# A change to a kernel

A Trainium2 kernel in raw Bass. Each change is traced through the code before it is run; then its result is given, and at the end why.

## The inputs

From the reference program:

~~~python
D_MODEL = 1024
BATCH = 1
SEQ = 256
DEPTH = 1
RWKV_WIDTH = D_MODEL // 2
RWKV_HEAD = 64
RWKV_HEADS = RWKV_WIDTH // RWKV_HEAD
DECAY_RANK = 64
AAA_RANK = 64
GATE_RANK = 128
RWKV_SPLITS = (RWKV_WIDTH, 2 * RWKV_WIDTH, 3 * RWKV_WIDTH,
               3 * RWKV_WIDTH + DECAY_RANK, 3 * RWKV_WIDTH + DECAY_RANK + AAA_RANK)
N_RWKV_COLS = 3 * RWKV_WIDTH + DECAY_RANK + AAA_RANK + GATE_RANK
LNX_EPS = 64e-5
S5_WIDTH = D_MODEL // 2
S5_GROUP = 16
S5_GROUPS = S5_WIDTH // S5_GROUP
S5_STATE = 64
STEP_MIN = 1e-3
STEP_MAX = 1e-1
N_IN_COLS = N_RWKV_COLS + S5_WIDTH + 2 * D_MODEL
D_FF = 256 * ((8 * D_MODEL // 3 + 255) // 256)
CONV_WIDTH = 3
NORM_EPS = 1e-6
DEPTH_2 = 2
CTX_LEN = 256
GRID_W = 64
GLA_HEADS = 4
GLA_KEY = D_MODEL // 2
GLA_VAL = D_MODEL
GLA_DK = GLA_KEY // GLA_HEADS
GLA_DV = GLA_VAL // GLA_HEADS
GLA_GATE_RANK = 16
GLA_TAU = 16.0
GLA_CHUNK = 64
MLA_HEADS = D_MODEL // 128
MLA_Q_RANK = 3 * D_MODEL // 8
MLA_KV_RANK = D_MODEL // 4
MLA_NOPE = 128
def setup_inputs(seed=0):
    out = dict(first_inputs(seed))
    for name, value in second_inputs(seed + 1).items():
        if name != "x":
            out[name + "_2"] = value
    return out
def setup_inputs(seed=0):
    import zlib
    import numpy as np
    out = dict(_drawn_inputs(seed))
    spreads = {}
    factors = {'b_gate': 8.0,
     'rwkv_w2': 8.0,
     'rwkv_lnx_b': 4.528,
     's5_a_re': 8.0,
     's5_b_glu': 8.0,
     'ffn_conv_b': 3.477,
     'ctx_2': 8.0,
     'c_ctx_2': 8.0,
     'b_ada_2': 6.305,
     'b_in_2': 8.0,
     'gla_wa_f_2': 8.0,
     'gla_ba_f_2': 44.443,
     'gla_wa_b_2': 8.0,
     'gla_ba_b_2': 33.67,
     'gla_norm_g_2': 8.0,
     'mla_q_norm_2': 8.0,
     'mla_kv_norm_2': 8.0,
     'mla_wuq_2': 8.0,
     'mla_wukv_2': 6.327,
     'mla_wo_2': 6.447,
     'conv_dw_2': 2.856,
     'conv_db_2': 8.0,
     'conv_ln_g_2': 35.404,
     'conv_ln_b_2': 64.0,
     'ffn_db_2': 8.0}
    for name, (base, spread) in spreads.items():
        noise = np.random.default_rng([zlib.crc32(name.encode()), seed]).standard_normal(out[name].shape)
        drawn = base * np.exp(spread * noise) if base else spread * noise
        out[name] = __import__('jax').numpy.asarray(drawn.astype(out[name].dtype))
    for name, factor in factors.items():
        out[name] = (out[name] * factor).astype(out[name].dtype)
    return out
~~~

## The kernel

This version passes the check below. Parts that the changes do not touch are left out, as marked.

~~~python
from contextlib import ExitStack
import numpy as np
import concourse.bass as bass
from concourse import mybir
P = 128
F32 = mybir.dt.float32
U32 = mybir.dt.uint32
ALU = mybir.AluOpType
ACT = mybir.ActivationFunctionType
AX_X = mybir.AxisListType.X
D = 1024
DT = D // P
TX = 256
# ... lines 14 to 26 left out
LAYERS = 2
# ... lines 28 to 31 left out
ALPHA = (2.0 * LAYERS) ** 0.25
CW = 31
CPAD = (CW - 1) // 2
# ... lines 35 to 149 left out
class Ffn:
# ... lines 151 to 157 left out
    def cols(self, c):
# ... lines 159 to 171 left out
    def before(self, key, back=1):
# ... lines 173 to 176 left out
        self.sem, self.table, self.n = sem, table, 0
    def step(self, name=None):
        self.n += 1
        if name is not None:
            self.table[name] = (self.sem, self.n)
        return 1
def build(nc, t_in, out, known):
    table, stream, slab_last, job_of, slab_at = {}, [], {}, {}, {}
    ctx = ExitStack()
    with ctx:
# ... lines 187 to 189 left out
        sem = lambda n: ctx.enter_context(nc.semaphore(n))
        vector_steps, scalar_steps, pool_steps = sem("vector_steps"), sem("scalar_steps"), sem("pool_steps")
# ... lines 192 to 218 left out
        X = alloc(DT, 512)
        eps_col = alloc(4)
# ... lines 221 to 224 left out
        def pc(key, i=0, n=1):
            c = PCOL[(key, i)] if (key, i) in PCOL else PCOL[key + (i,)]
            return par[:, c:c + n]
        pe = act = ve = po = None
        names = dict(loaded, V=vector_steps, A=scalar_steps, G=pool_steps, T=tensor_jobs)
        T, A, V, G = (Steps(x, table) for x in "TAVG")
        def step_of(step):
            if not known:
                return tensor_jobs, 1
            return names[known[step][0]], known[step][1]
        def at(step):
            return step_of(step)[1]
# ... lines 237 to 285 left out
        ph = alloc(9, 2, S5_TILES)
# ... lines 287 to 317 left out
        gl = alloc(2, 2, 512)
# ... lines 319 to 322 left out
        E = alloc(GH, 9, P)
# ... lines 324 to 334 left out
        lsg = E.rearrange("p a b c -> p (a b c)")
# ... lines 336 to 364 left out
        hc = lambda m: conv_slot[m + 2].rearrange("p (a b) -> p a b", b=TX + 2 * CPAD)
        acc = lambda m: conv_slot[m][:, 0:512]
# ... lines 367 to 412 left out
        def open_job(key, hold=False):
# ... lines 414 to 494 left out
            part_product(b, a11, src(0, 0), True).then_inc(tensor_jobs, T.step(("job", (key, "P1"))))
# ... lines 496 to 501 left out
            part_product(c, sums[0], turn(0), True).then_inc(tensor_jobs, T.step(("job", (key, "P5"))))
            pe.wait_ge(vector_steps, at(("S2", key)))
            pe.wait_ge(scalar_steps, at(("P1", key)))
            part_product(b, sums[1], turn(1), False).then_inc(tensor_jobs, T.step(("job", (key, "P6"))))
            a = open_job((key, "a"))[:, 0:hn]
            part_product(a, a12, src(1, 0), True).then_inc(tensor_jobs, T.step(("job", (key, "a"))))
            pe.wait_ge(vector_steps, at(("S3", key)))
            pe.wait_ge(scalar_steps, at(("P6", key)))
            part_product(b, a21, turn(2), False).then_inc(tensor_jobs, T.step(("job", (key, "P7"))))
            pe.wait_ge(vector_steps, at(("S4", key)))
            pe.wait_ge(scalar_steps, at(("P5", key)))
            part_product(c, sums[2], src(1, 1), False).then_inc(tensor_jobs, T.step(("job", (key, "c"))))
# ... lines 514 to 531 left out
            act.wait_ge(tensor_jobs, at(("job", (key, name))))
# ... lines 533 to 537 left out
            act.wait_ge(tensor_jobs, at(("job", (key, "b"))))
# ... lines 539 to 546 left out
            ve.wait_ge(tensor_jobs, at(("job", (key, "a"))))
# ... lines 548 to 551 left out
            ve.wait_ge(tensor_jobs, at(("job", (key, "c"))))
# ... lines 553 to 562 left out
        def t_pair(g, key, s, name, l, c1, c2, ready=None, first=False, product=part_product):
# ... lines 564 to 570 left out
            product(b, a11, src(0, 0), True).then_inc(tensor_jobs, T.step(("job", (key, "P1"))))
# ... lines 572 to 577 left out
            product(c, sums[0], turn(0), True).then_inc(tensor_jobs, T.step(("job", (key, "P5"))))
            pe.wait_ge(vector_steps, at(("S2", key)))
            pe.wait_ge(scalar_steps, at(("P1", key)))
            product(b, sums[1], turn(1), False).then_inc(tensor_jobs, T.step(("job", (key, "P6"))))
            a = open_job((key, "a"))[:, 0:hn]
            product(a, a12, src(1, 0), True).then_inc(tensor_jobs, T.step(("job", (key, "a"))))
            pe.wait_ge(vector_steps, at(("S3", key)))
            pe.wait_ge(scalar_steps, at(("P6", key)))
            product(b, a21, turn(2), False).then_inc(tensor_jobs, T.step(("job", (key, "P7"))))
            pe.wait_ge(vector_steps, at(("S4", key)))
            pe.wait_ge(scalar_steps, at(("P5", key)))
            product(c, sums[2], src(1, 1), False).then_inc(tensor_jobs, T.step(("job", (key, "c"))))
# ... lines 590 to 606 left out
        def a_pair_part(g, key, i, scale=1.0, bias=None):
            name, bk, read = UP_PARTS[i]
            old = g.before(key)
            act.wait_ge(tensor_jobs, at(("job", (key, name))))
# ... lines 611 to 619 left out
        def v_pair_parts(g, key, dst, scale=1.0, view=lambda x: x, then=None):
# ... lines 621 to 626 left out
                    ve.wait_ge(tensor_jobs, at(("job", (key, job))))
# ... lines 628 to 661 left out
                        ins.then_inc(tensor_jobs, T.step(("job", (f.tag, "dn", p, bk))))
# ... lines 663 to 677 left out
        def v_down_parts(f, p, dst, store=None, first_done=None):
# ... lines 679 to 686 left out
                ve.wait_ge(tensor_jobs, at(("job", key)))
                return bank(key)[:, x * f.hn:(x + 1) * f.hn]
            def done(bk):
# ... lines 690 to 715 left out
        def project(key, name, l, ms, kt, rhs, n, ready=None):
# ... lines 717 to 735 left out
                        ins.then_inc(tensor_jobs, T.step(("job", key)) if j < len(jobs_) - 1 else close_job(key))
        def bank(key):
            return ps[:, job_of[key], :]
        def ones_sum(key, src, kt, n, stat="ones"):
# ... lines 740 to 749 left out
        def both_tables():
            act.add_instruction(mybir.InstLoadActFuncSet(name=nc.get_next_instruction_name(), engine=mybir.EngineType.Activation, act_func_set_id=LN_EXP_SET))
        def a_rstd(tag):
            both_tables()
            act.wait_ge(tensor_jobs, at(("job", (tag, "ms"))))
# ... lines 755 to 767 left out
        def v_norm(tag, src, dst, gain, resid=None):
# ... lines 769 to 784 left out
        def t_gate1(j):
            c = NRW + RW + 2 * j * P
            project(("g", j), "w_in", 0, [c, c + P], DT, lambda k: h[:, k, :], TX)
# ... lines 788 to 790 left out
                act.wait_ge(tensor_jobs, at(("job", (which, j))))
                act.copy(dst, bank((which, j)).rearrange("p (a b) -> p a b", b=TX)).then_inc(scalar_steps, A.step(("free", (which, j))))
        def a_gate1(j):
            act.wait_ge(tensor_jobs, at(("job", ("g", j))))
            for e in range(2):
                act.activation(gates[:, 2 * j + e, :], bank(("g", j))[:, e * TX:(e + 1) * TX], ACT.Sigmoid,
                                      bias=pc("b_gate", 2 * j + e)).then_inc(scalar_steps, A.step(("free", ("g", j)) if e else None))
# ... lines 798 to 805 left out
        def a_prep():
# ... lines 807 to 811 left out
                    act.wait_ge(tensor_jobs, at(("job", (n, j))))
# ... lines 813 to 816 left out
                act.wait_ge(tensor_jobs, at(("job", ("zg", j))))
# ... lines 818 to 820 left out
            both_tables()
            act.wait_ge(vector_steps, at("kkmax"))
            act.activation(r4["tA"], r4["tA"], ACT.Ln).then_inc(scalar_steps, A.step())
            act.wait_ge(scalar_steps, A.n)
            act.activation(r4["tA"], r4["tA"], ACT.Exp, scale=-0.5).then_inc(scalar_steps, A.step("kknorm"))
            act.wait_ge(vector_steps, at("cum"))
            act.activation(r4["e1"], r4["cum"], ACT.Exp, scale=-LOG_DECAY).then_inc(scalar_steps, A.step("e1"))
            act.activation(r4["e3"], r4["cum"], ACT.Exp, scale=LOG_DECAY).then_inc(scalar_steps, A.step("e3"))
            act.wait_ge(vector_steps, at("cumprev"))
            act.wait_ge(tensor_jobs, at(("job", ("ss", 1))))
            act.activation(r4["e2"], r4["lw"], ACT.Exp, scale=-LOG_DECAY).then_inc(scalar_steps, A.step("e2"))
            a_gate1(7)
        def t_prep(fill):
            fill[0]()
            pe.wait_ge(scalar_steps, at("tw"))
            pe.wait_ge(loaded["rows1"], at("loaded_rows1"))
            for j in range(2):
                o = open_job(("zw", j))
                for e in range(2):
                    m = 2 * j + e
                    ins = pe.matmul(o[:, e * TX:(e + 1) * TX], rows1[0:64, m * P:(m + 1) * P], tw[0:64, :], start=True, stop=True)
                ins.then_inc(tensor_jobs, close_job(("zw", j)))
            for j in range(2):
                o = open_job(("za", j))
                for e in range(2):
                    m = 2 * j + e
                    ins = pe.matmul(o[:, e * TX:(e + 1) * TX], rows1[64:128, m * P:(m + 1) * P], rk[64:128, 12, :], start=True, stop=True)
                ins.then_inc(tensor_jobs, close_job(("za", j)))
            pe.wait_ge(scalar_steps, at("sg"))
            for j in range(2):
                o = open_job(("zg", j))
                for e in range(2):
                    m = 2 * j + e
                    ins = pe.matmul(o[:, e * TX:(e + 1) * TX], rows1[:, 512 + m * P:512 + (m + 1) * P], sg, start=True, stop=True)
                ins.then_inc(tensor_jobs, close_job(("zg", j)))
            fill[1]()
            pe.wait_ge(scalar_steps, at("kksq"))
            for j in range(2):
                o = open_job(("ss", j))
                ins = pe.matmul(o, C["blk64"], flat(r4["e2"])[:, j * 512:(j + 1) * 512], start=True, stop=True)
                ins.then_inc(tensor_jobs, close_job(("ss", j)))
            fill[2]()
            pe.wait_ge(vector_steps, at("rkp"))
            for j in range(2):
                o = open_job(("bo", j))
                ins = pe.matmul(o, C["blk64"], flat(r4["tB"])[:, j * 512:(j + 1) * 512], start=True, stop=True)
                ins.then_inc(tensor_jobs, close_job(("bo", j)))
# ... lines 868 to 882 left out
                ve.wait_ge(tensor_jobs, at(("job", ("ss", j))))
# ... lines 884 to 912 left out
                ve.wait_ge(tensor_jobs, at(("job", ("bo", j))))
# ... lines 914 to 933 left out
                    act.wait_ge(tensor_jobs, at(("job", ("tr", n, tt))))
# ... lines 935 to 961 left out
                    ve.wait_ge(tensor_jobs, at(("job", ("gr", n, e))))
# ... lines 963 to 995 left out
            act.wait_ge(tensor_jobs, at(("job", ("ch", s, e))))
# ... lines 997 to 1000 left out
            ve.wait_ge(tensor_jobs, at(("job", ("ch", s, e))))
# ... lines 1002 to 1004 left out
                ve.tensor_tensor(flat(mats(e, res)), flat(mats(e, res)), o, ALU.add).then_inc(vector_steps, V.step(("free", ("ch", s, e))))
# ... lines 1006 to 1039 left out
                act.wait_ge(tensor_jobs, at(("job", ("w", e))))
# ... lines 1041 to 1044 left out
                act.wait_ge(tensor_jobs, at(("job", ("tat", q))))
# ... lines 1046 to 1050 left out
                act.wait_ge(tensor_jobs, at(("job", ("u0", e))))
# ... lines 1052 to 1104 left out
                    ve.wait_ge(tensor_jobs, at(("job", ("us", c))))
# ... lines 1106 to 1108 left out
                    ve.wait_ge(tensor_jobs, at(("job", ("su", c))))
# ... lines 1110 to 1120 left out
                act.wait_ge(tensor_jobs, at(("job", ("y", c))))
# ... lines 1122 to 1126 left out
                act.wait_ge(tensor_jobs, at(("job", ("yv", j))))
# ... lines 1128 to 1144 left out
                ve.wait_ge(tensor_jobs, at(("job", ("ym", j))))
# ... lines 1146 to 1173 left out
                ve.tensor_scalar(s["t0"], s["th"], 0.5, add, ALU.mult, ALU.add).then_inc(vector_steps, V.step())
# ... lines 1175 to 1186 left out
            ve.tensor_scalar(s["t0"], s["em"], -1.0, 1.0, ALU.mult, ALU.add).then_inc(vector_steps, V.step())
# ... lines 1188 to 1194 left out
            ve.tensor_tensor(s["t0"], s["s"], s["s"], ALU.mult).then_inc(vector_steps, V.step())
# ... lines 1196 to 1215 left out
            ve.tensor_tensor(s["t0"], s["t1"], ai, ALU.mult).then_inc(vector_steps, V.step())
# ... lines 1217 to 1246 left out
                ve.tensor_tensor(s["t0"], ph[:, k, 0, :], ph[:, k, 0, :], ALU.mult).then_inc(vector_steps, V.step())
# ... lines 1248 to 1253 left out
                ve.tensor_tensor(ph[:, k + 1, 0, :], s["t0"], s["t1"], ALU.subtract).then_inc(vector_steps, V.step("rot"))
# ... lines 1255 to 1283 left out
                act.wait_ge(tensor_jobs, at(("job", ("bt", g))))
# ... lines 1285 to 1290 left out
            ve.wait_ge(tensor_jobs, at(("job", ("bu", s))))
# ... lines 1292 to 1294 left out
            ve.tensor_tensor(fwd2, bu, sin, ALU.mult).then_inc(vector_steps, V.step(("free", ("bu", s))))
# ... lines 1296 to 1304 left out
                ve.wait_ge(tensor_jobs, at(("job", ("ys", s // 4 - 1))))
# ... lines 1306 to 1319 left out
            ve.wait_ge(tensor_jobs, at(("job", ("ys", m))))
# ... lines 1321 to 1333 left out
                act.wait_ge(tensor_jobs, at(("job", ("gl", j))))
# ... lines 1335 to 1365 left out
                ve.wait_ge(tensor_jobs, at(("job", ("bs", j))))
# ... lines 1367 to 1490 left out
        def more_ada(n=1):
            for _ in range(n):
                t_ada(ada_done[0] // ADA, ada_done[0] % ADA)
                ada_done[0] += 1
# ... lines 1495 to 1516 left out
        def a_mod(l, part, n, ready):
            act.wait_ge(vector_steps, at(("mod", l)))
            for k in range(DT):
                act.wait_ge(*step_of(ready(k)))
                for c in range(n // TX):
                    act.activation(H[:, k, c * TX:(c + 1) * TX], X[:, k, c * TX:(c + 1) * TX], ACT.Identity,
# ... lines 1523 to 1526 left out
        def t_gla_in(l, n):
# ... lines 1528 to 1531 left out
            for m in range(0, 4, 2):
                if n == 512:
                    t_pair(g, ("qp", l, m), s, "w_in_2", l, IN0["q"] + m * P, IN0["q"] + (m + 1) * P)
# ... lines 1535 to 1541 stand in the diff
            return a.rearrange("p (a b) -> p a b", b=P)
        def a_gla_in(l, n):
            g = in_pairs[l]
            for m in range(2):
                act.wait_ge(tensor_jobs, at(("job", ("k", l, m))))
                if m == 0:
                    act.wait_ge(vector_steps, at(("b2_free", l)))
                act.activation(kT[:, m, :], bank(("k", l, m)), ACT.Identity, bias=pc(("b_in", l, "k"), m)).then_inc(scalar_steps, A.step(("free", ("k", l, m))))
            key, b = ("kp", l, 2), [pc(("b_in", l, "k"), m) for m in (2, 3)]
            for i, bias in enumerate((b[0], None, b[0], b[1])):
# ... lines 1552 to 1557 left out
            if n == 512:
# ... lines 1559 to 1567 stand in the diff
                    a_pair_part(g, key, i)
                act.wait_ge(tensor_jobs, at(("job", (key, "b"))))
                act.copy(vt[:, 0:2, (2 * j + 1) * P:(2 * j + 2) * P], token_pairs(bank((key, "b"))[:, 0:TX])).then_inc(scalar_steps, A.step(("free", (key, "b"))))
        def v_gla_in(l, n):
# ... lines 1572 to 1595 left out
            ve.wait_ge(*step_of("loaded_rowsl%d" % l))
            for j in range(4):
# ... lines 1598 to 1602 left out
                cols = slice(2 * j * P, (2 * j + 2) * P)
                ve.tensor_tensor(vt[:, :, cols], vt[:, :, cols], v_bias[:, cols].unsqueeze(1).to_broadcast([P, 4, 2 * P]), ALU.add).then_inc(vector_steps, V.step())
# ... lines 1605 to 1612 left out
        def t_gate2(l, ph):
            tiles = dict(phases(l))[ph]
            pe.wait_ge(scalar_steps, at(("free", ("lr", l))))
            pe.wait_ge(*step_of("loaded_rowsl%d" % l))
            for d in range(2):
                for i, tt in enumerate(tiles):
                    o = open_job(("gz", l, ph, d, i))
                    p0 = 32 * d
                    ins = pe.matmul(o, lr[p0:p0 + 17, tt * P:(tt + 1) * P], rowsl[p0:p0 + 17, :], start=True, stop=True)
# ... lines 1622 to 1627 stand in the diff
            if ph == "c" and l > 0:
                act.wait_ge(vector_steps, at(("b2_free", l)))
            js = [(d, i) for d in range(2) for i in range(2)]
            for n, (d, i) in enumerate(js):
                act.wait_ge(tensor_jobs, at(("job", ("gz", l, ph, d, i))))
                act.activation(tq[n], bank(("gz", l, ph, d, i)), ACT.Abs).then_inc(scalar_steps, A.step())
                act.activation(gl[:, d, i, :], bank(("gz", l, ph, d, i)), ACT.Relu, scale=-1.0).then_inc(scalar_steps, A.step(("free", ("gz", l, ph, d, i))))
            if between is not None:
                between()
            both_tables()
            act.wait_ge(scalar_steps, A.n)
            act.activation(lsg_, lsg_, ACT.Exp, scale=-1.0).then_inc(scalar_steps, A.step())
            act.wait_ge(scalar_steps, A.n)
            act.activation(lsg_, lsg_, ACT.Ln, bias=eps_col[:, 2:3]).then_inc(scalar_steps, A.step(("lsg", l, ph)))
        def v_gate2(l, ph):
            ve.wait_ge(scalar_steps, at(("lsg", l, ph)))
            ve.tensor_tensor(gl.rearrange("p a b c -> p (a b c)"), gl.rearrange("p a b c -> p (a b c)"), gate_tmp(ph), ALU.add).then_inc(vector_steps, V.step(("gl", l, ph)))
# ... lines 1645 to 1651 left out
        def t_gla_D(l, u, ph, i, d, tt):
            need_o, need_s = needs(l, ph, i)
            if i == 0:
                pe.wait_ge(vector_steps, at(("gl", l, ph)))
                pe.wait_ge(*step_of("loaded_two%d" % l))
# ... lines 1657 to 1722 left out
        def t_gla(l):
# ... lines 1724 to 1726 left out
            for u in range(8):
                if u < 7:
                    t_gla_D(l, u + 1, *us[u + 1])
                if u == 2:
                    t_gate2(l, "x")
                t_gla_att(l, u, *us[u])
                t_fill(l, u)
# ... lines 1734 to 1740 stand in the diff
                t_r(l, 512 if l == 0 else TX, m)
            if l == 0:
                more_ada(ADA_FILL.get(place, 0))
        def a_fill(l, place):
            for m in R_FILL[l].get(place, ()):
                a_r(l, 512 if l == 0 else TX, m)
        def a_gla_cum(l, u, ph, i, d, tt):
            need_o, need_s = needs(l, ph, i)
            if i == 0 and d == 0:
                act.wait_ge(vector_steps, at(("gl", l, ph)))
# ... lines 1751 to 1758 left out
            act.activation(E[:, :, 7, :], o, ACT.Exp, scale=-1.0 / 16).then_inc(scalar_steps, A.step(("free", ("D", l, u, "c"))))
# ... lines 1760 to 1764 left out
        def a_gla_E(l, u, ph, i, d, tt):
            if needs(l, ph, i)[0]:
                for lev in range(LEVELS):
                    act.wait_ge(vector_steps, at(("diff", l, u, lev)))
                    for half in range(2):
                        e_ = halves(E[:, :, lev, :], lev, half)
                        act.activation(e_, e_, ACT.Exp, scale=(-1.0 if half != d else 1.0) / 16).then_inc(scalar_steps, A.step(("E", l, u, lev)))
# ... lines 1772 to 2016 left out
        def a_gate(l, n, b, m, gbuf):
# ... lines 2018 to 2020 left out
            act.activation(gbuf[:, m % 2, 0:n], bank(("gt", l, b, m))[:, 0:n], ACT.Sigmoid,
                                  bias=pc(("b_in", l, "gate"), b * DT + m)).then_inc(scalar_steps, A.step(("free", ("gt", l, b, m))))
# ... lines 2023 to 2025 left out
        def v_branch_c(l, n):
# ... lines 2027 to 2032 left out
            for i, m in enumerate((2, 4, 6)):
                pair_sums(g, i + 1)
                key = ("cp", l, m)
                def gated(e, c):
                    cols = slice(c * hn, (c + 1) * hn)
                    ve.wait_ge(vector_steps, V.n)
                    ve.tensor_tensor(gct[:, e, cols], gct[:, e, cols], gtc[:, m + e, cols], ALU.mult).then_inc(vector_steps, V.step())
# ... lines 2040 to 2046 left out
        def v_branch(l, n, b, gbuf, tbuf, stop=DT):
            for m in range(stop):
# ... lines 2049 to 2053 left out
                else:
                    ve.tensor_tensor(tbuf[:, m % 2, 0:n], bank(("br2", l, b, m))[:, 0:n], g_, ALU.mult).then_inc(vector_steps, V.step(("free", ("br2", l, b, m))))
# ... lines 2056 to 2063 stand in the diff
            t_pair(g, ("cqp", l, 0), s, "w_in_2", l, IN0["cq"], IN0["cq"] + P)
# ... lines 2065 to 2080 left out
            for m in range(2, DT):
                if l in GLU_LAYERS:
                    t_pair(g, ("up2", l, m), s, "w_in_2", l, IN0["cg"] + m * P, IN0["ca"] + m * P)
# ... lines 2084 to 2089 left out
        def a_mla_in(l, n):
# ... lines 2091 to 2108 left out
            act.activation(rsm[:, 0:n], bank(("cqn", l))[:, 0:n], ACT.Ln, bias=eps_col[:, 0:1], scale=1.0 / 384).then_inc(scalar_steps, A.step(("free", ("cqn", l))))
            act.wait_ge(scalar_steps, A.n)
            act.activation(rsm[:, 0:n], rsm[:, 0:n], ACT.Exp, scale=-0.5).then_inc(scalar_steps, A.step(("cqr", l)))
# ... lines 2112 to 2319 left out
        def t_mla(l, n):
            t_mla_in(l, n)
            parts = dict(qn=t_mla_qn, kn=t_mla_kn, vh=t_mla_vh, qr=t_mla_qr, qrs=t_mla_qrs)
# ... lines 2323 to 2343 left out
        def a_mla(l, n):
            a_mla_in(l, n)
            parts = dict(qn=a_mla_qn, kn=a_mla_kn, vh=a_mla_vh, qr=a_mla_qr, qrs=lambda *x: None)
            for w in ("qr", "qn", "kn", "vh"):
                parts[w](l, n, 0)
            for hd in range(MH + 1):
                for qt, k0 in qtiles(n):
# ... lines 2351 to 2359 left out
                    if hd < MH:
# ... lines 2361 to 2366 stand in the diff
            taps = 1 if l == 0 else 3
            done = 20 if l == 0 else 40
            for hd in range(MH + 1):
                for qt, k0 in qtiles(n):
# ... lines 2371 to 2374 left out
                        v_mla_norm(l, n, *old, qtiles(n)[old[1]][1])
# ... lines 2376 to 2382 stand in the diff
                    if old is not None:
# ... lines 2384 to 2389 stand in the diff
        def a_glu(l, n, m):
            act.wait_ge(tensor_jobs, at(("job", ("cg", l, m))))
            if m >= 2:
                act.wait_ge(vector_steps, at(("free", ("ca", l, m - 2))))
# ... lines 2394 to 2397 left out
        def v_glu_close(l, m):
            key, hn = ("up2", l, m), glu_pairs[l].hn
            x = hc(m)[:, :, CPAD:CPAD + TX]
            o = [x[:, c, :] if l == 0 else x[:, 0, c * hn:(c + 1) * hn] for c in range(2)]
            ve.wait_ge(pool_steps, at(("hc0", l, m)))
            ve.wait_ge(scalar_steps, at(("glu", l, m)))
            ve.wait_ge(vector_steps, V.n)
            ve.scalar_tensor_tensor(out=o[1], in0=glu_pairs[l].part[:, 1, :], scalar=pc(("b_in", l, "ca"), m), in1=gtm[:, m % 2, hn:2 * hn],
                                    op0=ALU.add, op1=ALU.mult).then_inc(vector_steps, V.step(("ctx", key)))
            ve.wait_ge(tensor_jobs, at(("job", (key, "b"))))
# ... lines 2408 to 2413 stand in the diff
            ve.wait_ge(scalar_steps, at(("free", ("cg", l, m))))
            ve.scalar_tensor_tensor(out=hc(m)[:, 0:n // TX, CPAD:CPAD + TX],
                                            in0=bank(("ca", l, m))[:, 0:n].rearrange("p (a b) -> p a b", b=TX),
# ... lines 2417 to 2428 stand in the diff
                ve.wait_ge(vector_steps, V.n)
                for e in range(2):
                    o_ = acc(m + e)[:, 0:n].rearrange("p (a b) -> p a b", b=TX)
                    s_ = hc(m + e)[:, 0:n // TX, j:j + TX]
                    if j == 0:
                        ve.tensor_scalar(o_, s_, pc(("conv_dw", l, j), m + e), pc(("conv_db", l), m + e), ALU.mult, ALU.add).then_inc(vector_steps, V.step())
                    else:
                        ve.scalar_tensor_tensor(out=o_, in0=s_, scalar=pc(("conv_dw", l, j), m + e), in1=o_,
                                                        op0=ALU.mult, op1=ALU.add).then_inc(vector_steps, V.step(("dwc", l, m + e)))
        def t_branch_c(l, n):
            for m in range(DT):
                if m == 2:
                    if l == 0:
                        more_ada()
# ... lines 2443 to 2445 left out
                project(("gt", l, 2, m), "w_in_2", l, [IN0["gate"] + 2 * D + m * P], DT, hr(n), n)
# ... lines 2447 to 2451 left out
        def a_branch_c(l, n):
            for m in range(DT):
# ... lines 2454 to 2463 left out
                act.activation(gtc[:, m, 0:n], bank(("gt", l, 2, m))[:, 0:n], ACT.Sigmoid,
                                      bias=pc(("b_in", l, "gate"), 2 * DT + m)).then_inc(scalar_steps, A.step(("free", ("gt", l, 2, m))))
# ... lines 2466 to 2519 left out
        def t_ln_close(tag, n, fill=None):
# ... lines 2521 to 2529 left out
            pe.matmul(o[:, 0:n], C["ones"], X[:, DT - 1, 0:n], start=False, stop=True, skip_group_check=True).then_inc(
# ... lines 2531 to 2534 left out
        def a_ln_squares(tag, n, ks):
            for k in ks:
                act.wait_ge(vector_steps, at((tag, "cen", k)))
                act.activation(gtc[:, k, 0:n], X[:, k, 0:n], ACT.Square).then_inc(scalar_steps, A.step((tag, "sq", k)))
        def a_ln_close(tag, n, nxt, ks=range(DT)):
# ... lines 2540 to 2544 left out
            act.activation(lnS[:, 0:n], lnq[:, 1, 0:n], ACT.Ln, bias=eps_col[:, 0:1]).then_inc(scalar_steps, A.step())
            act.wait_ge(scalar_steps, A.n)
            act.activation(lnS[:, 0:n], lnS[:, 0:n], ACT.Exp, scale=-0.5).then_inc(scalar_steps, A.step((tag, "rs")))
# ... lines 2548 to 2550 left out
            for k in range(DT):
                act.wait_ge(vector_steps, at((tag, "nrm", k)))
                for c in range(n // TX):
                    cols = slice(c * TX, (c + 1) * TX)
                    act.activation(H[:, k, cols], X[:, k, cols], ACT.Identity, bias=a[:, DT + k, c:c + 1],
                                   scale=a[:, k, c:c + 1]).then_inc(scalar_steps, A.step(("H", *nxt, k)))
        def v_coef(l, part, gain, beta):
# ... lines 2558 to 2560 left out
            ve.tensor_tensor(a[:, 0:DT, :], up, by(gain), ALU.mult).then_inc(vector_steps, V.step())
# ... lines 2562 to 2567 stand in the diff
                g, hn = mix_pairs[l], n // 2
# ... lines 2569 to 2574 stand in the diff
                def resid(e, c):
                    ve.wait_ge(vector_steps, V.n)
                    x = X[:, m + e, c * hn:(c + 1) * hn]
                    ve.scalar_tensor_tensor(out=x, in0=gct[:, e, c * hn:(c + 1) * hn], scalar=mod[:, l, gate * DT + m + e, col(c):col(c) + 1],
# ... lines 2579 to 2582 left out
                ve.wait_ge(tensor_jobs, at(("job", (key, "b"))))
# ... lines 2584 to 2591 stand in the diff
                                                op0=ALU.mult, op1=ALU.add).then_inc(vector_steps, V.step((tag, "cen", k)))
# ... lines 2593 to 2595 left out
            def off_mean(k):
                ve.scalar_tensor_tensor(out=X[:, k, 0:n], in0=bank((tag, "delta"))[:, 0:n], scalar=-1.0 / D, in1=X[:, k, 0:n],
# ... lines 2598 to 2601 left out
            def block_resid(m, c):
                ve.wait_ge(vector_steps, V.n)
                w = n // TX
                gain_ = mod[:, l, gate * DT + m, c if w == 2 else 0:(c if w == 2 else 0) + 1]
                x = X[:, m, f.cols(c)]
# ... lines 2607 to 2623 left out
            ve.tensor_tensor(lnS[:, 0:n], X[:, 4, 0:n], X[:, 5, 0:n], ALU.add).then_inc(vector_steps, V.step())
            def close_sixth():
                centred(DT - 2)
                ve.wait_ge(vector_steps, V.n)
                ve.tensor_tensor(lnS[:, 0:n], lnS[:, 0:n], X[:, DT - 2, 0:n], ALU.add).then_inc(vector_steps, V.step((tag, "rest")))
# ... lines 2629 to 2800 left out
        def v_conv2(l, n, m):
            e, c = m % 2, n // TX
            ve.wait_ge(scalar_steps, at(("z2", l, m)))
            for j in (0, 2):
                ve.wait_ge(vector_steps, V.n)
                for g in range(2):
                    o_ = zb2[e][:, g, 0:n].rearrange("p (a b) -> p a b", b=TX)
                    ve.scalar_tensor_tensor(out=o_, in0=z2[e][:, g, 0:c, j:j + TX], scalar=pc(("ffn_dw", l, j), g * FT + m),
                                                    in1=o_, op0=ALU.mult, op1=ALU.add).then_inc(vector_steps, V.step(("cz", l, m)))
# ... lines 2810 to 2818 left out
        def _(tensor):
# ... lines 2820 to 2830 left out
            for p in range(8):
                if p % 2 == 0 and p:
                    t_s5y(p // 2 - 1)
                if p < 7:
                    t_s5bu(2 * p + 2)
                    t_s5bu(2 * p + 3)
                if p < 7:
                    t_gate1(p)
            more_ada()
            t_s5y(3)
            more_ada()
            t_s5c()
            t_prep((more_ada, more_ada, lambda: t_gate1(7)))
            more_ada()
            t_tr()
            more_ada(2)
            t_gram()
# ... lines 2848 to 2850 left out
            more_ada(2)
            t_merge_s5((0,))
            t_y()
            more_ada()
            t_merge1()
            more_ada()
            t_norm("n3")
            t_ffn1()
            for l in range(LAYERS):
# ... lines 2860 to 2868 left out
                t_ln_close(("l1", l), n, more_ada if l == 0 else None)
# ... lines 2870 to 2874 left out
        def _(scalar):
# ... lines 2876 to 2883 left out
            a_s5bt()
            a_cond()
            a_proj1("p", (2, 3, 4, 5, 6))
            for p in range(8):
                if p < 7:
                    a_gate1(p)
            a_s5c()
            a_prep()
            a_tr()
            for s in range(len(CHAIN)):
# ... lines 2894 to 2922 left out
        def _(vector):
# ... lines 2924 to 2926 left out
            ve.memset(eps_col[:, 0:1], EPS).then_inc(vector_steps, V.step())
            ve.memset(eps_col[:, 1:2], LNX_EPS).then_inc(vector_steps, V.step())
            ve.memset(eps_col[:, 2:3], 1.0).then_inc(vector_steps, V.step("consts"))
# ... lines 2930 to 2962 left out
            table[("b2_free", 0)] = table[("n4", "res", DT - 1)]
            for l in range(LAYERS):
# ... lines 2965 to 2968 left out
                v_branch_0(l, n)
# ... lines 2970 to 2975 stand in the diff
                v_ln_close(l, n, "wo2", 2, ("l1", l), ("ln1_g", l), ("ln1_b", l), (l, 1))
                v_ffn2(l, n)
                v_ln_close(l, n, "fd", 5, ("l2", l), ("ln2_g", l), ("ln2_b", l), (l + 1, 0) if l + 1 < LAYERS else None)
                table[("b2_free", l + 1)] = table[(("l2", l), "out", DT - 1)]
        @block.gpsimd
        def _(gpsimd):
            nonlocal po
            po = gpsimd
            po.wait_ge(loaded["par"], at("loaded_par"))
            po.dma_start(flat(cond), t_in["cond"]).then_inc(loaded["cond"], 16)
            po.dma_start(flat_of(s5b), t_in["s5b"]).then_inc(loaded["s5"], 16)
            po.dma_start(flat_of(s5c), t_in["s5c"]).then_inc(loaded["s5"], 16)
            po.wait_ge(vector_steps, at(("free", ("ys", 3))))
            po.dma_start(rows1, t_in["rows1"]).then_inc(loaded["rows1"], 16)
            po.wait_ge(vector_steps, at("rwkv_done"))
            po.dma_start(X[:, :, TX:512], t_in["ctx"]).then_inc(loaded["ctx"], 16)
            po.wait_ge(vector_steps, at(("b2_free", 0)))
            for l in range(LAYERS):
                if l:
                    po.wait_ge(vector_steps, at(("b2_free", l)))
                po.dma_start(rowsl, t_in["rowsl"][l]).then_inc(loaded["rowsl%d" % l], 16)
                po.dma_start(v_bias, t_in["v_bias"][l]).then_inc(loaded["rowsl%d" % l], 16)
                po.dma_start(two, t_in["two"]).then_inc(loaded["two%d" % l], 16)
# ... lines 2999 to 3004 stand in the diff
                sp.dma_start(xT[:, 4 * e:4 * e + 4, :], t_in["x"][:, 4 * e:4 * e + 4, :]).then_inc(loaded["x%d" % e], 16)
# ... lines 3006 to 3014 left out
            sp.dma_start(out, X[:, :, 0:TX]).then_inc(out_stored, 16)
# ... lines 3016 to 3095 left out
~~~

## The check

Each version is built for the chip and then run in the instruction-level simulator with its race detector on. The run must end, and the outputs must be finite and agree with the reference within bounds. A version can fail by a data race, a semaphore race, a deadlock, NaN or inf, wrong values, a read of memory that it has not written, or a refusal by the build. The simulator fills memory that was never written with NaN and refuses most reads of bytes that still belong to an earlier tile.

## Change 1, to the kernel above

~~~diff
--- before.py
+++ after.py
@@ -1535,7 +1535,8 @@
                 else:
                     for e in range(2):
                         project(("q", l, m + e), "w_in_2", l, [IN0["q"] + (m + e) * P], DT, hr(n), n)
-            t_gate2(l, "c")
+                if m == 0:
+                    t_gate2(l, "c")
             for j in range(4):
                 t_pair(g, ("vp", l, j), s, "w_in_2", l, IN0["v"] + 2 * j * P, IN0["v"] + (2 * j + 1) * P, product=turned_product)
         def token_pairs(a):
@@ -1559,9 +1560,15 @@
                 act.wait_ge(vector_steps, at(("q_bias", l)))
                 for m in range(0, 4, 2):
                     b = [q_bias[:, l, m + e:m + e + 1] for e in range(2)]
+                    steps = a_gate2_steps(l, "c", 4) if m else [None] * 4
                     for i, bias in enumerate((b[0], None, b[0], b[1])):
                         a_pair_part(g, ("qp", l, m), i, scale=float(GDK ** -0.5), bias=bias)
-            a_gate2(l, "c")
+                        if m:
+                            steps[i]()
+                    if m == 0:
+                        a_gate2_read(l, "c")
+            else:
+                a_gate2(l, "c")
             for j in range(4):
                 key = ("vp", l, j)
                 for i in range(4):
@@ -1622,6 +1629,25 @@
                     ins.then_inc(tensor_jobs, close_job(("gz", l, ph, d, i)))
         def gate_tmp(ph):
             return lsg[:, 0:2048] if ph == "c" else flat(rg)[:, 2048:4096]
+        def a_gate2_read(l, ph):
+            lsg_ = gate_tmp(ph)
+            if ph == "c" and l > 0:
+                act.wait_ge(vector_steps, at(("b2_free", l)))
+            for n, (d, i) in enumerate([(d, i) for d in range(2) for i in range(2)]):
+                act.wait_ge(tensor_jobs, at(("job", ("gz", l, ph, d, i))))
+                act.activation(lsg_[:, n * 512:(n + 1) * 512], bank(("gz", l, ph, d, i)), ACT.Abs).then_inc(scalar_steps, A.step())
+                act.activation(gl[:, d, i, :], bank(("gz", l, ph, d, i)), ACT.Relu, scale=-1.0).then_inc(scalar_steps, A.step(("free", ("gz", l, ph, d, i))))
+        def a_gate2_steps(l, ph, parts):
+            w = 2048 // parts
+            def step(i):
+                cols = gate_tmp(ph)[:, i * w:(i + 1) * w]
+                if i == 0:
+                    both_tables()
+                act.wait_ge(scalar_steps, A.n)
+                act.activation(cols, cols, ACT.Exp, scale=-1.0).then_inc(scalar_steps, A.step())
+                act.wait_ge(scalar_steps, A.n)
+                act.activation(cols, cols, ACT.Ln, bias=eps_col[:, 2:3]).then_inc(scalar_steps, A.step(("lsg", l, ph)))
+            return [lambda i=i: step(i) for i in range(parts)]
         def a_gate2(l, ph, between=None):
             lsg_ = gate_tmp(ph)
             tq = [lsg_[:, 0:512], lsg_[:, 512:1024], lsg_[:, 1024:1536], lsg_[:, 1536:2048]]
@@ -1734,7 +1760,7 @@
                 t_gla_S(l, u, *us[u])
                 t_gla_O(l, u, *us[u])
             t_fill(l, "end")
-        R_FILL = [{u: (u,) for u in range(8)}, {"start": (0,), 0: (1,), 2: (2, 3), 4: (4,), 5: (5,), 6: (6,), 7: (7,)}]
+        R_FILL = [{"start": (0,), 0: (1,), 1: (2,), 2: (3,), 3: (4,), 4: (5,), 5: (6,), 6: (7,)}, {"start": (0,), 0: (1,), 2: (2, 3), 4: (4,), 5: (5,), 6: (6,), 7: (7,)}]
         ADA_FILL = {"start": 1, 1: 1, 2: 1, 3: 1, 4: 1, 5: 1, 6: 1, "end": 1}
         def t_fill(l, place):
             for m in R_FILL[l].get(place, ()):
@@ -2056,8 +2082,8 @@
                     ve.wait_ge(vector_steps, V.n)
                     ve.tensor_tensor(Y[:, m, 0:n], Y[:, m, 0:n], tbuf[:, m % 2, 0:n], ALU.add).then_inc(vector_steps, V.step(("Y", l, b, m)))
                 if b == 1:
-                    t0, step = (68, 7) if l == 0 else (88, 5)
-                    v_taps(l, n, min(t0 + step * m, 4 * CW), min(t0 + step * (m + 1), 4 * CW))
+                    t0, step = done_taps[l], 5 if l == 0 else 4
+                    v_taps(l, n, min(t0 + step * m, 3 * CW), min(t0 + step * (m + 1), 3 * CW))
             ve.wait_ge(vector_steps, V.n)
         def t_mla_in(l, n):
             g, s = glu_pairs[l], gate_src[l]
@@ -2361,6 +2387,7 @@
                         for w in next_parts(n, hd, qt):
                             parts[w](l, n, hd + 1)
             a_mla_o(l, n, MH - 1)
+        done_taps = {}
         def v_mla(l, n):
             v_mla_in(l, n)
             v_mla_head_in(l, n, 0)
@@ -2376,7 +2403,7 @@
                     if hd + 1 < MH and n == TX and qt == 1:
                         v_mla_head_in(l, n, hd + 1)
                     if hd < MH:
-                        more = taps + (qt % 2 if l == 0 else 0)
+                        more = min((1, 1, 1, 2)[qt] if l == 0 else 2, 3 * CW - done)
                         v_taps(l, n, done, done + more)
                         done += more
                     old = later(n, hd, qt, 2)
@@ -2384,6 +2411,7 @@
                         v_mla_pt(l, n, *old, qtiles(n)[old[1]][1])
                     if hd + 1 < MH and n > TX and qt == 2:
                         v_mla_head_in(l, n, hd + 1)
+            done_taps[l] = done
         def t_glu(l, n, m):
             project(("cg", l, m), "w_in_2", l, [IN0["cg"] + m * P], DT, hr(n), n)
             project(("ca", l, m), "w_in_2", l, [IN0["ca"] + m * P], DT, hr(n), n)
@@ -2408,6 +2436,7 @@
             ve.scalar_tensor_tensor(out=o[0], in0=bank((key, "b"))[:, 0:hn], scalar=pc(("b_in", l, "ca"), m), in1=gtm[:, m % 2, 0:hn],
                                     op0=ALU.add, op1=ALU.mult).then_inc(vector_steps, V.step(("free", (key, "b"))))
             table[("C22", key)] = table[("ctx", key)]
+            table[("hc", l, m)] = table[("free", (key, "b"))]
         def v_glu(l, n, m):
             ve.wait_ge(pool_steps, at(("hc0", l, m)))
             ve.wait_ge(tensor_jobs, at(("job", ("ca", l, m))))
@@ -2417,12 +2446,26 @@
                                             scalar=pc(("b_in", l, "ca"), m),
                                             in1=gtm[:, m % 2, 0:n].rearrange("p (a b) -> p a b", b=TX),
                                             op0=ALU.add, op1=ALU.mult).then_inc(vector_steps, V.step(("free", ("ca", l, m))))
+            table[("hc", l, m)] = table[("free", ("ca", l, m))]
         def p_pads(l):
             po.wait_ge(vector_steps, at(("gla_unit", l, 7)))
             for m in range(DT):
                 if m == CSLOT0 - 2:
                     po.wait_ge(vector_steps, at(("free", ("br2", l, 0, DT - 1))))
                 po.memset(conv_slot[m + 2], 0.0).then_inc(pool_steps, G.step(("hc0", l, m)))
+        def p_taps(l, n):
+            for j in range(CW):
+                po.wait_ge(pool_steps, G.n)
+                for m in (DT - 2, DT - 1):
+                    if j == 0:
+                        po.wait_ge(*step_of(("hc", l, m)))
+                    o_ = acc(m)[:, 0:n].rearrange("p (a b) -> p a b", b=TX)
+                    s_ = hc(m)[:, 0:n // TX, j:j + TX]
+                    if j == 0:
+                        po.tensor_scalar(o_, s_, pc(("conv_dw", l, j), m), pc(("conv_db", l), m), ALU.mult, ALU.add).then_inc(pool_steps, G.step())
+                    else:
+                        po.scalar_tensor_tensor(out=o_, in0=s_, scalar=pc(("conv_dw", l, j), m), in1=o_,
+                                                op0=ALU.mult, op1=ALU.add).then_inc(pool_steps, G.step(("dwp", l, m)))
         def v_taps(l, n, a, b):
             for t in range(a, b):
                 m, j = t // CW * 2, t % CW
@@ -2562,6 +2605,8 @@
             ve.tensor_tensor(a[:, DT:2 * DT, :], up, by(beta), ALU.mult).then_inc(vector_steps, V.step())
             ve.wait_ge(vector_steps, V.n)
             ve.tensor_tensor(a[:, DT:2 * DT, :], a[:, DT:2 * DT, :], mod[:, l, 3 * part * DT:(3 * part + 1) * DT, :], ALU.add).then_inc(vector_steps, V.step(("coef", l, part)))
+        def part_of(gate):
+            return gate // 3
         def v_ln_close(l, n, jobname, gate, tag, gain, beta, nxt):
             paired = jobname == "wo2"
             if paired:
@@ -2569,6 +2614,9 @@
                 v_turns(mix_src[l])
             if nxt is not None:
                 v_coef(*nxt, gain, beta)
+                ve.wait_ge(vector_steps, V.n)
+                for key in (gain, beta):
+                    ve.tensor_scalar(pc(key, 0, DT), pc(key, 0, DT), ALPHA, None, ALU.mult).then_inc(vector_steps, V.step())
             def out_pair(m, first_done=None):
                 key = ("wp", l, m)
                 col = lambda c: c if n == 512 else 0
@@ -2584,8 +2632,9 @@
                 x = X[:, m + 1, 0:hn]
                 ve.scalar_tensor_tensor(out=x, in0=bank((key, "b"))[:, 0:hn], scalar=mod[:, l, gate * DT + m + 1, 0:1],
                                         in1=x, op0=ALU.mult, op1=ALU.add).then_inc(vector_steps, V.step(("free", (key, "b"))))
-            for m in range(DT):
-                ve.tensor_scalar(X[:, m, 0:n], X[:, m, 0:n], ALPHA, None, ALU.mult).then_inc(vector_steps, V.step())
+            if (l, part_of(gate)) == (0, 0):
+                for m in range(DT):
+                    ve.tensor_scalar(X[:, m, 0:n], X[:, m, 0:n], ALPHA, None, ALU.mult).then_inc(vector_steps, V.step())
             ve.wait_ge(vector_steps, V.n)
             def off_pivot(k):
                 ve.scalar_tensor_tensor(out=X[:, k, 0:n], in0=bank((tag, "pivot"))[:, 0:n], scalar=-1.0 / (PIVOT * P), in1=X[:, k, 0:n],
@@ -2970,6 +3019,8 @@
                 v_mla(l, n)
                 v_branch(l, n, 1, gtm, gtmp)
                 for k in range(DT):
+                    if k >= DT - 2:
+                        ve.wait_ge(pool_steps, at(("dwp", l, k)))
                     v_ln_sum(("cl", l), acc, n, k)
                 v_ln(("cl", l), acc, n)
                 v_branch_c(l, n)
@@ -2999,6 +3050,7 @@
                 for u, unit_ in enumerate(units(l)):
                     p_gla_prod(l, u, *unit_)
                 p_pads(l)
+                p_taps(l, 512 if l == 0 else TX)
         @block.sync
         def _(sp):
             for e in range(2):
~~~

### Trace

1. The hunks in order.
 - `t_gla_in`: the four `gz` jobs of phase "c" move between q pairs 0 and 2.
 - `a_gla_in`: for n = 512, `a_gate2` becomes `a_gate2_read` after pair 0 and four `a_gate2_steps` inside pair 2. For n = 256 it stays whole.
 - New helpers on `gate_tmp` (2048 columns), `gl` and `eps_col`.
 - `R_FILL[0]`: each r tile moves one place earlier.
 - `v_branch`, `v_mla`, `done_taps`: the Vector taps stop at 3 * CW = 93.
 - `v_glu_close`, `v_glu`: new name `("hc", l, m)`.
 - `p_taps`: Pool computes the convolution of m = 6 and 7, on `conv_slot` and `pool_steps`.
 - `v_ln_close`: ALPHA folded into the gain and beta columns of `par`. The X scaling remains only at (0, 0).
 - Vector body: wait on `("dwp", l, k)` for k = 6, 7. Gpsimd body: `p_taps` after `p_pads`.

2. Gate order on TensorE and ScalarE, layer 0. TensorE issues qp0, gz x4, qp2, vp. ScalarE takes qp0 parts, the gz reads, qp2 parts, vp. Could a bank wait close a cycle? The gz banks need frees of earlier jobs only, and ScalarE reaches the gz jobs before any qp2 part, so both follow one order. In layer 1 TensorE issues q0, q1, gz, q2, q3. ScalarE's `a_gate2` needs gz only, so it does not wait on q2. `t_gate2` needs `("free", ("lr", l))`, whose producer is in omitted lines and cannot be confirmed from the print.

3. The split steps. Step 0 waits `A.n`, which counts all the Abs and Relu writes, then runs Exp on columns 0:512 and, after another `A.n` wait, Ln. Step 3 covers 1536:2048. The name `("lsg", l, ph)` is set four times and the last one stays. A wait for that value covers all four, since every ScalarE step increments the same semaphore by one. Could a part's activation between steps need another table? The load happens at i = 0. The parts visibly take a scale and a bias, but their function is in omitted lines. Per the Trainium skill's page "ScalarE: Activation LUTs", cheap functions such as copy and identity are in every set. Whether `lsg` overlays a buffer that qp2 still uses depends on omitted allocation lines.

4. `R_FILL[0]`: m = 4 now lands at place 3. `gate_tmp("x")` is `flat(rg)[:, 2048:4096]`, and if `rg` holds 512 columns per m, tile 4 starts at 2048. Can `a_r` overwrite the temporary while Vector still reads it? In `t_gla` at u = 3, `t_gla_D(l, 4, ...)` comes before `t_fill(l, 3)`. For the first unit of phase x (i == 0) it has `pe.wait_ge(vector_steps, at(("gl", l, ph)))`, which is the Vector step that read `gate_tmp`. If unit 4 is that unit (two directions by two tiles per phase), the r matmul follows it, and ScalarE must wait for that matmul's result. Tile 3, at place 2, ends at column 2048 and does not touch the temporary. The old m = 3 at place 3 sat behind the same TensorE wait, so ScalarE already had its gate work ahead of that fill. The move of m = 0 to "start" rests on omitted code.

5. The ALPHA fold. `v_coef` reads the plain gain and beta, then `ve.wait_ge(vector_steps, V.n)` lets it finish, and only then are the columns scaled in place. The later wait before `off_pivot` covers the scaling. H is formed from the normalised X and the unscaled coefficients. For calls (0, 2), (0, 5) and (1, 2) `nxt` is set, so the output X carries ALPHA into the next residual. Call (1, 5) has `nxt` None, so the final output is unscaled. Only (0, 0) scales X explicitly. Each residual gets ALPHA once, as before.

6. Tap counts on Vector. In layer 0, `done` starts at 20 and rises by 1, 1, 1, 2 over qt, so 5 per head. Over 8 heads that gives 60. The cap is `3 * CW - done` and 93 is not reached, so `done_taps[0]` = 20 + 40 = 60. Then `v_branch` adds 5 per m from 60: 60..65, up to 95, capped at 93. Every tap 0..92 is done. In layer 1, 40 plus 2 per unit, with two qt per head, gives 72. Then 4 per m reaches 104, capped at 93. Taps 62..92 are those of m = 4 and 5, by `m, j = t // CW * 2, t % CW`. The counts are complete.

7. The names for Pool. `("hc", l, m)` copies the Vector step of the last write of `hc(m)`. In `v_glu_close` this is the o[0] write, later than o[1]. `step_of` gives `vector_steps` and that count. Pool's own `po.wait_ge(pool_steps, G.n)` before each j orders its accumulations. Vector waits for `("dwp", l, k)` before its sums. Write-then-read of `hc(6)`, `hc(7)` and the final accumulators is ordered.

8. What does Pool overwrite? `hc = lambda m: conv_slot[m + 2]...` and `acc = lambda m: conv_slot[m][:, 0:512]`. So acc(6) is slot 6, which is also hc(4), and acc(7) is slot 7, which is also hc(5). The scheme slides: a pair's accumulator takes the slots of the input pair before it. With all taps on Vector, m = 6 started at t = 93, after tap 92 had read hc(4) and hc(5), with a wait at `V.n` in between.

9. In `p_taps` at j = 0, m = 6, the only waits are `po.wait_ge(pool_steps, G.n)` and `po.wait_ge(*step_of(("hc", l, m)))` with m = 6. Then `po.tensor_scalar(o_, s_, ...)` writes slot 6, columns 0:512. Is the write of hc(6) perhaps after Vector's last read of hc(4)? The up2 pairs for m = 2..7 are issued in `t_mla_in`. `v_mla` calls `v_mla_in` first and then resumes taps at 20 or 40, so the natural place of the glu closings is there, though its body is omitted. Even with the closings later, nothing in `p_taps` names a tap step. Vector's reads of hc(4) and hc(5) at taps 62..92 happen in the last heads of `v_mla` and in `v_branch` with b = 1: in layer 0 `v_mla` ends at 60, so every one of them is in `v_branch`.

10. Does anything else order the two? Vector waits on Pool only through `("dwp", l, k)`, after `v_branch`, so Pool need not be done before the taps. Pool waits on no `("dwc", l, 4)` or `("dwc", l, 5)`. Pool can write slots 6 and 7 while Vector has yet to read hc(4) and hc(5), and would probably have replaced the inputs well before tap 62. This is an unordered write against reads in SBUF. The values of channels m = 4 and 5 would be wrong too, but the race detector sees the pair of accesses first.

11. Remaining place: `po.scalar_tensor_tensor` has SBUF operands only, so no PSUM rule is broken. The Trainium skill does not say whether the build takes that operation on GpSimd, which leaves a small chance of a refusal.

12. Weighing. The gate split, the fill shift and the ALPHA fold close as far as the printed lines show. The fault is the slot overlap: Pool's acc(6) and acc(7) are hc(4) and hc(5), and no wait covers Vector's taps 62..92. It is present in both layers, and the first meeting is in layer 0. The forecast is a data race. A refusal at build time and plain wrong values rank behind it.

Verdict before the run: it fails with a data race (chance of passing: 4 in 100).

### Result

The version was refused by the build.

~~~text
ValueError: I-23106: Engine Pool is invalid for TensorScalarPtr instruction. Must be DVE. A scalar_tensor_tensor runs only on the Vector engine (DVE), and the compiler refuses the program. Use nc.vector.scalar_tensor_tensor
  line 3136, in make: stream, table = build(nc, t_in, out, known)
  line 3031, in build: @block.gpsimd
  line 3053, in _: p_taps(l, 512 if l == 0 else TX)
  line 2467, in p_taps: po.scalar_tensor_tensor(out=o_, in0=s_, scalar=pc(("conv_dw", l, j), m), in1=o_,
~~~

## Trying a fix

The build refuses TensorScalarPtr on Pool. The message's line 2467 is the `po.scalar_tensor_tensor` that `p_taps` added, first reached at j = 1, m = 6; both `po.tensor_scalar` calls at j = 0 had gone through. A repair must split each tap into a product and an addition, which needs a temporary. Steps 8 to 10 also hold: slots 6 and 7 are `hc(4)` and `hc(5)`, so Pool must wait for tap 92. After it, slot 7 is free while m = 6 runs, and slot 8, `hc(6)`, once m = 6 is finished, so `acc(m + 1)` serves both if the tiles run in turn. The change also dropped the Vector name `("dwc", l, m)` for m = 6 and 7, which left-out lines likely wait on; Vector can supply it by adding the bias.

~~~diff
--- before.py
+++ after.py
@@ -2455,16 +2455,16 @@
                 po.memset(conv_slot[m + 2], 0.0).then_inc(pool_steps, G.step(("hc0", l, m)))
         def p_taps(l, n):
-            for j in range(CW):
-                po.wait_ge(pool_steps, G.n)
-                for m in (DT - 2, DT - 1):
-                    if j == 0:
-                        po.wait_ge(*step_of(("hc", l, m)))
-                    o_ = acc(m)[:, 0:n].rearrange("p (a b) -> p a b", b=TX)
+            po.wait_ge(vector_steps, at(("dwc", l, DT - 3)))
+            for m in (DT - 2, DT - 1):
+                po.wait_ge(*step_of(("hc", l, m)))
+                o_ = acc(m)[:, 0:n].rearrange("p (a b) -> p a b", b=TX)
+                t_ = acc(m + 1)[:, 0:n].rearrange("p (a b) -> p a b", b=TX)
+                for j in range(CW):
                     s_ = hc(m)[:, 0:n // TX, j:j + TX]
-                    if j == 0:
-                        po.tensor_scalar(o_, s_, pc(("conv_dw", l, j), m), pc(("conv_db", l), m), ALU.mult, ALU.add).then_inc(pool_steps, G.step())
-                    else:
-                        po.scalar_tensor_tensor(out=o_, in0=s_, scalar=pc(("conv_dw", l, j), m), in1=o_,
-                                                op0=ALU.mult, op1=ALU.add).then_inc(pool_steps, G.step(("dwp", l, m)))
+                    po.wait_ge(pool_steps, G.n)
+                    po.tensor_scalar(t_ if j else o_, s_, pc(("conv_dw", l, j), m), None, ALU.mult).then_inc(pool_steps, G.step())
+                    if j:
+                        po.wait_ge(pool_steps, G.n)
+                        po.tensor_tensor(o_, o_, t_, ALU.add).then_inc(pool_steps, G.step(("dwp", l, m)))
         def v_taps(l, n, a, b):
             for t in range(a, b):
@@ -3022,4 +3022,6 @@
                     if k >= DT - 2:
                         ve.wait_ge(pool_steps, at(("dwp", l, k)))
+                        ve.tensor_scalar(acc(k)[:, 0:n], acc(k)[:, 0:n], pc(("conv_db", l), k), None, ALU.add).then_inc(vector_steps, V.step(("dwc", l, k)))
+                        ve.wait_ge(vector_steps, V.n)
                     v_ln_sum(("cl", l), acc, n, k)
                 v_ln(("cl", l), acc, n)
~~~

No fused operation is left on Pool, and every product and addition waits on `G.n`. Pool begins after the last `dwc` step of m = 5, so all of Vector's reads of slots 6 and 7 come first; Vector reaches that step without Pool's result, so no cycle forms there. Each tile gets its bias once. is unchanged; the remaining risks are left-out users of the slots, and the gate split, the earlier r tiles and the ALPHA fold. Chance of passing: 60 in 100.

The patched version passed the check.

The run confirms that the build accepts `po.tensor_scalar` and `po.tensor_tensor` on Pool and that the whole change then passes; it was not run on a chip. The patch cures the refusal and the slot overlap. It gives up the overlap of Pool's taps with Vector's first 93 and moves the bias to Vector. The need for the `dwc` names of m = 6 and 7 was a guess at left-out lines, and no run tested that line or the new tap wait alone. The "must" of the try holds only if the taps stay on Pool: the message itself names `nc.vector.scalar_tensor_tensor`, so issuing them on Vector again would also end the refusal.

## Why change 1 failed

The deciding rule is the builder's: the fused multiply and add of `scalar_tensor_tensor` is an operation of the Vector engine alone, whatever its operands and waits. Before the change every convolution tap ran on `ve`, so the rule was met. By the code a second rule applies: a write to a slot must be ordered after the other engine's last read of it. Vector's program order, with a wait on `V.n` before each tap, had supplied that.

On a chip. The build refuses this version, so no program exists and nothing reaches a chip.

The trace in hindsight. Step 11 met the deciding line and passed on: "so no PSUM rule is broken". Legal memory was taken as nearly enough, and the engine's right to the operation was left as "a small chance of a refusal". The printed code showed a warning sign: every printed `scalar_tensor_tensor` of the kernel before the change is issued on `ve`, while Pool's printed compute there is only `memset`. That is a hint, not a proof.

Step 12 ranked the refusal behind the race, although a refusal, if it comes, precedes any simulated access. Step 10's "the race detector sees the pair of accesses first" fell with it. Its "Vector waits on Pool only through `("dwp", l, k)`" is also false as written: `v_glu` and `v_glu_close` wait for the `hc0` steps. Those steps precede `p_taps` in Pool's order, and a wait of Vector on a Pool step does not order Pool's writes after Vector's taps.

The overlap in steps 8 to 10 stands by the code, but no run shows it. The patched version closes it with Pool's wait on the last `dwc` step of m = 5. The conclusion of step 6 holds on a recount, but one figure is off: in layer 0, 5 per m from 60 reaches 100 before the cap, not 95. The cap of 93 is met at m = 6 either way.

To carry over. When a change moves work from Vector to Pool, check first that each operation in the moved loop, including the branch taken only after the first trip, is one the builder accepts on Pool; `scalar_tensor_tensor` is not. Settle such a question first, since a refusal stops the build before any race can be seen. Then check which slots the moved loop overwrites, because the order that one engine's queue and waits gave is lost across two engines.
